# A change to a kernel

A Trainium2 kernel in Tile. Each change is traced through the code before it is run; then its result is given, and at the end why.

## The reference

~~~python
import math
import jax
import jax.numpy as jnp
from jax import lax
import numpy as np
D_MODEL = 1024
BATCH = 1
SEQ = 4096
DEPTH = 1
DEC_BATCH = 8
DEC_SEQ = 8
PAST_LEN = 4096
PAGE_SIZE = 128
HEAD_DIM = 64
ATTN_HEADS = D_MODEL // 128
KV_HEADS = max(1, ATTN_HEADS // 4)
Q_PER_KV = ATTN_HEADS // KV_HEADS
ATTN_DIM = ATTN_HEADS * HEAD_DIM
KV_DIM = KV_HEADS * HEAD_DIM
WINDOW = 128
ATTN_BLOCK = WINDOW
MEM_HEADS = 4
MEM_DIM = MEM_HEADS * HEAD_DIM
N_MEM = 256
CONV_DIM = D_MODEL - ATTN_DIM - MEM_DIM
CONV_W = 3
CONV_BUF = CONV_W - 1
MIX_DIM = CONV_DIM + ATTN_DIM + MEM_DIM
IN_DIM = 4 * CONV_DIM + 2 * ATTN_DIM + 2 * KV_DIM + 2 * MEM_DIM
RMS_EPS = 1e-6
kernel_name = "hymba_conv_swa_sink_memxattn_step"
def _rmsnorm(x, g):
    xf = x.astype(jnp.float32)
    r = lax.rsqrt(jnp.mean(xf * xf, axis=-1, keepdims=True) + RMS_EPS)
    return (xf * r).astype(x.dtype) * g
def _split_cols(z):
    sizes = (CONV_DIM, CONV_DIM, CONV_DIM, CONV_DIM,
             ATTN_DIM, KV_DIM, KV_DIM, ATTN_DIM, MEM_DIM, MEM_DIM)
    idx, acc = [], 0
    for s in sizes[:-1]:
        acc += s
        idx.append(acc)
    return jnp.split(z, idx, axis=-1)
def _sink_attend(q, k, v, sink, mask):
    s = jnp.einsum('...qkgd,...skd->...kgqs', q, k).astype(jnp.float32) * (HEAD_DIM ** -0.5)
    s = jnp.where(mask, s, -jnp.inf)
    sk = sink.astype(jnp.float32)[:, :, None]
    m = jnp.maximum(jnp.max(s, axis=-1), sk)
    p = jnp.exp(s - m[..., None])
    p = p / (jnp.sum(p, axis=-1) + jnp.exp(sk - m))[..., None]
    return jnp.einsum('...kgqs,...skd->...qkgd', p.astype(v.dtype), v)
def _window_prompt(q, k, v, sink):
    b, s = q.shape[0], q.shape[1]
    nb = s // ATTN_BLOCK
    qb = q.reshape(b, nb, ATTN_BLOCK, KV_HEADS, Q_PER_KV, HEAD_DIM)
    kb = k.reshape(b, nb, ATTN_BLOCK, KV_HEADS, HEAD_DIM)
    vb = v.reshape(b, nb, ATTN_BLOCK, KV_HEADS, HEAD_DIM)
    kk = jnp.concatenate([jnp.concatenate([jnp.zeros_like(kb[:, :1]), kb[:, :-1]], axis=1), kb], axis=2)
    vv = jnp.concatenate([jnp.concatenate([jnp.zeros_like(vb[:, :1]), vb[:, :-1]], axis=1), vb], axis=2)
    a = jnp.arange(ATTN_BLOCK)[:, None]
    j = jnp.arange(2 * ATTN_BLOCK)[None, :]
    diff = a + ATTN_BLOCK - j
    blk = jnp.arange(nb)[:, None, None]
    valid_key = (blk * ATTN_BLOCK + j[None] - ATTN_BLOCK) >= 0
    mask = (diff >= 0)[None] & (diff < WINDOW)[None] & valid_key
    o = _sink_attend(qb, kk, vv, sink, mask[None, :, None, None])
    return o.reshape(b, s, ATTN_DIM)
def _window_sample(q, k, v, buf_k, buf_v, sink):
    n, t = q.shape[0], q.shape[1]
    kk = jnp.concatenate([buf_k, k], axis=1)
    vv = jnp.concatenate([buf_v, v], axis=1)
    i = jnp.arange(t)[:, None]
    j = jnp.arange(WINDOW + t)[None, :]
    diff = i + WINDOW - j
    mask = (diff >= 0) & (diff < WINDOW)
    o = _sink_attend(q, kk, vv, sink, mask)
    return o.reshape(n, t, ATTN_DIM), kk[:, -WINDOW:], vv[:, -WINDOW:]
def _mem_attend(q, mk, mv):
    s = jnp.einsum('nthd,nmhd->nhtm', q, mk).astype(jnp.float32) * (HEAD_DIM ** -0.5)
    p = jax.nn.softmax(s, axis=-1)
    o = jnp.einsum('nhtm,nmhd->nthd', p.astype(mv.dtype), mv)
    return o.reshape(q.shape[0], q.shape[1], MEM_DIM)
def _layer(x, conv_buf, buf_k, buf_v, mem_k, mem_v, g_pre, g_post, w_in, conv_w, sink, w_out, prompt):
    n, t = x.shape[0], x.shape[1]
    h = _rmsnorm(x, g_pre)
    z = h @ w_in
    cb, cc, ch, cg, q, k, v, ag, mq, mg = _split_cols(z)
    u = cc * ch
    up = jnp.concatenate([conv_buf, u], axis=1)
    conv = conv_w[0] * up[:, 0:t] + conv_w[1] * up[:, 1:t + 1] + conv_w[2] * up[:, 2:t + 2]
    out_a = jax.nn.silu(cg) * cb * conv
    new_conv = up[:, -CONV_BUF:]
    q = q.reshape(n, t, KV_HEADS, Q_PER_KV, HEAD_DIM)
    k = k.reshape(n, t, KV_HEADS, HEAD_DIM)
    v = v.reshape(n, t, KV_HEADS, HEAD_DIM)
    sink_g = sink.reshape(KV_HEADS, Q_PER_KV)
    if prompt:
        o_b = _window_prompt(q, k, v, sink_g)
        new_k, new_v = k[:, -WINDOW:], v[:, -WINDOW:]
    else:
        o_b, new_k, new_v = _window_sample(q, k, v, buf_k, buf_v, sink_g)
    out_b = jax.nn.silu(ag) * o_b
    o_c = _mem_attend(mq.reshape(n, t, MEM_HEADS, HEAD_DIM), mem_k, mem_v)
    out_c = jax.nn.silu(mg) * o_c
    y = jnp.concatenate([out_a, out_b, out_c], axis=-1) @ w_out
    return x + _rmsnorm(y, g_post), new_conv, new_k, new_v
def setup_inputs(seed: int = 0) -> dict:
    key = jax.random.key(seed)
    ks = jax.random.split(key, 20)
    f32 = jnp.float32
    nrm = lambda k, shp, sc: jax.random.normal(k, shp, f32) * sc
    return {
        "x_prompt": nrm(ks[0], (BATCH, SEQ, D_MODEL), 1.0),
        "x_sample": nrm(ks[1], (DEC_BATCH, DEC_SEQ, D_MODEL), 1.0),
        "mem_prompt": nrm(ks[2], (BATCH, N_MEM, D_MODEL), 1.0),
        "cache_win_k": nrm(ks[3], (DEPTH, DEC_BATCH, WINDOW, KV_HEADS, HEAD_DIM), 1.0),
        "cache_win_v": nrm(ks[4], (DEPTH, DEC_BATCH, WINDOW, KV_HEADS, HEAD_DIM), 1.0),
        "state_conv": nrm(ks[5], (DEPTH, DEC_BATCH, CONV_BUF, CONV_DIM), 1.0),
        "cache_mem_k": nrm(ks[6], (DEPTH, DEC_BATCH, N_MEM, MEM_HEADS, HEAD_DIM), 1.0),
        "cache_mem_v": nrm(ks[7], (DEPTH, DEC_BATCH, N_MEM, MEM_HEADS, HEAD_DIM), 1.0),
        "norm_pre": 1.0 + nrm(ks[8], (DEPTH, D_MODEL), 0.05),
        "norm_post": 1.0 + nrm(ks[9], (DEPTH, D_MODEL), 0.05),
        "norm_mem": 1.0 + nrm(ks[10], (DEPTH, D_MODEL), 0.05),
        "w_in": nrm(ks[11], (DEPTH, D_MODEL, IN_DIM), D_MODEL ** -0.5),
        "conv_w": nrm(ks[12], (DEPTH, CONV_W, CONV_DIM), CONV_W ** -0.5),
        "attn_sinks": nrm(ks[13], (DEPTH, ATTN_HEADS), 0.5),
        "w_mem_kv": nrm(ks[14], (DEPTH, D_MODEL, 2 * MEM_DIM), D_MODEL ** -0.5),
        "w_out": nrm(ks[15], (DEPTH, MIX_DIM, D_MODEL), MIX_DIM ** -0.5),
    }
def reference(x_prompt, x_sample, mem_prompt, cache_win_k, cache_win_v, state_conv,
              cache_mem_k, cache_mem_v, norm_pre, norm_post, norm_mem, w_in, conv_w,
              attn_sinks, w_mem_kv, w_out):
    xp, xs = x_prompt, x_sample
    bp, m = mem_prompt.shape[0], mem_prompt.shape[1]
    wkp, wvp, cvp, mkp, mvp, wks, wvs, cvs = [], [], [], [], [], [], [], []
    for l in range(DEPTH):
        mkv = _rmsnorm(mem_prompt, norm_mem[l]) @ w_mem_kv[l]
        mk = mkv[..., :MEM_DIM].reshape(bp, m, MEM_HEADS, HEAD_DIM)
        mv = mkv[..., MEM_DIM:].reshape(bp, m, MEM_HEADS, HEAD_DIM)
        zero_buf = jnp.zeros((xp.shape[0], CONV_BUF, CONV_DIM), xp.dtype)
        xp, cb_p, k_p, v_p = _layer(xp, zero_buf, None, None, mk, mv, norm_pre[l], norm_post[l],
                                    w_in[l], conv_w[l], attn_sinks[l], w_out[l], True)
        xs, cb_s, k_s, v_s = _layer(xs, state_conv[l], cache_win_k[l], cache_win_v[l],
                                    cache_mem_k[l], cache_mem_v[l], norm_pre[l], norm_post[l],
                                    w_in[l], conv_w[l], attn_sinks[l], w_out[l], False)
        wkp.append(k_p); wvp.append(v_p); cvp.append(cb_p); mkp.append(mk); mvp.append(mv)
        wks.append(k_s); wvs.append(v_s); cvs.append(cb_s)
    return (xp, xs, jnp.stack(wkp), jnp.stack(wvp), jnp.stack(cvp), jnp.stack(mkp), jnp.stack(mvp),
            jnp.stack(wks), jnp.stack(wvs), jnp.stack(cvs))
_drawn_inputs = setup_inputs
def setup_inputs(seed=0):
    import zlib
    import numpy as np
    out = dict(_drawn_inputs(seed))
    spreads = {}
    factors = {'attn_sinks': 8.0}
    for name, (base, spread) in spreads.items():
        noise = np.random.default_rng([zlib.crc32(name.encode()), seed]).standard_normal(out[name].shape)
        drawn = base * np.exp(spread * noise) if base else spread * noise
        out[name] = jnp.asarray(drawn.astype(out[name].dtype))
    for name, factor in factors.items():
        out[name] = (out[name] * factor).astype(out[name].dtype)
    return out
~~~

## The kernel

This version passes the check below. Parts that the changes do not touch are left out, as marked.

~~~python
from contextlib import ExitStack
import concourse.bass as bass
import concourse.tile as tile
from concourse import mybir
from concourse.masks import make_identity
from concourse._compat import with_exitstack
F32 = mybir.dt.float32
F32R = mybir.dt.float32r
U8 = mybir.dt.uint8
AF = mybir.ActivationFunctionType
ALU = mybir.AluOpType
AX = mybir.AxisListType
P = 128
# ... lines 14 to 23 left out
CT = 256
NCH = 4096 // CT
EPS = 1e-6
SCALE = 0.125
# ... lines 28 to 35 left out
def hybrid_layer(ctx: ExitStack, tc: tile.TileContext, a: dict):
    nc = tc.nc
    TE, V, S, G, DMA = nc.tensor, nc.vector, nc.scalar, nc.gpsimd, nc.sync
    const = ctx.enter_context(tc.tile_pool(name="const", bufs=1))
    tiny = ctx.enter_context(tc.tile_pool(name="tiny", bufs=3))
    gpre = const.tile([P, KT], F32, name="gpre")
    S.dma_start(gpre, a["gpre"])
    ident = const.tile([P, P], F32, name="ident")
# ... lines 44 to 57 left out
    wa = ctx.enter_context(tc.tile_pool(name="wa", bufs=3 * NP_))
# ... lines 59 to 62 left out
    place = ctx.enter_context(tc.tile_pool(name="place", bufs=1)).tile([P, 2 * KH * HW + 32], F32, name="place")
    place = place[:, : 2 * KH * HW].rearrange("p (a k n) -> p a k n", a=2, k=KH)
    hxp = pa.enter_context(tc.tile_pool(name="hx", bufs=4))
# ... lines 66 to 69 left out
    def z_pool(where, name, w=2):
        return where.enter_context(tc.tile_pool(name=name, bufs=1))
    def open_phase(ph):
# ... lines 73 to 82 left out
        else:
            tp = [own.enter_context(tc.tile_pool(name=f"t2{n}", bufs=3)) for n in "ab"]
            z = [z_pool(own, n) for n in ("z8", "z9", "y0", "y1", "z10", "y2")]
            zp[2], zp[1] = [z[0], z[1], z[4]], [z[2], z[3], z[5]]
        if ph < 2:
            tp = own.enter_context(tc.tile_pool(name=f"t{ph}", bufs=(7, 9)[ph]))
# ... lines 89 to 110 left out
    late = []
    def flush():
        for fn in late:
# ... lines 114 to 131 left out
        copy = S.copy(w[:, 0], raw)
# ... lines 133 to 227 left out
        acc = rows[b]
# ... lines 229 to 253 left out
        in_turn(V.tensor_tensor(x, x, rb.unsqueeze(1).to_broadcast([P, KH, HW]), op=ALU.mult))
# ... lines 255 to 269 left out
    def split(src, name):
        hi = hp.tile([P, KH, XR], F32R, tag="hi", name=f"hi{name}")[:, :, :HW]
        lo = hp.tile([P, KH, XR], F32R, tag="lo", name=f"lo{name}")[:, :, :HW]
        S.copy(hi, src)
        V.tensor_tensor(lo, src, f(hi), op=ALU.subtract)
        return hi, lo
    def product(w, h, bank, first=True, last=True):
# ... lines 277 to 285 left out
        add = lambda dst, other: V.tensor_tensor(dst, c, other, op=ALU.add)
# ... lines 287 to 314 left out
        V.tensor_tensor(lo, z, f(hi), op=ALU.subtract)
# ... lines 316 to 326 left out
        S.activation(th, z, AF.Tanh, scale=0.5)
        V.scalar_tensor_tensor(th, th, 1.0, z, op0=ALU.add, op1=ALU.mult)
# ... lines 329 to 337 left out
        S.activation(th, zg, AF.Tanh, scale=0.5)
        V.scalar_tensor_tensor(zg, th, 1.0, zg, op0=ALU.add, op1=ALU.mult)
# ... lines 340 to 344 left out
        V.scalar_tensor_tensor(zg, zb, 0.5, zg, op0=ALU.mult, op1=ALU.mult)
# ... lines 346 to 359 left out
        acc = temp(f"cacc{b}_{ct}")[:, :n]
# ... lines 361 to 375 left out
    def finish(ph, b, zz, second):
        jobs = []
        for qi, pair in enumerate(PHASES[ph]):
            z, ct = zz[qi // 2][second][:, qi % 2], pair[second]
            if ct < 8:
                if not second and qi % 2:
                    jobs.append(lambda z=z, c=ct // 4: finish_conv_gate(b, c, z))
                elif second and qi % 2:
                    z1, z2 = zz[qi // 2]
                    zq = z1[:, 0], z2[:, 0], z1[:, 1], z2[:, 1]
                    jobs.append(lambda zq=zq, c=ct // 4: finish_conv(b, c, *zq))
            elif ct == 13:
                jobs.append(lambda z=z: finish_v(b, z))
            elif ct in (8, 9, 14, 15, 16, 17):
                idx = ct - 6 if ct < 12 else ct - 10
                jobs.append(lambda z=z, idx=idx: finish_gate(b, z, idx))
            else:
                idx = 0 if ct == 12 else ct - 9 if ct < 12 else ct - 15
                jobs.append(lambda z=z, idx=idx: finish_parts(b, z, idx, second))
        return jobs
    ws = {}
    hs = {}
    xs = {}
    steps = [(ph, b, p) for ph in range(3) for b in range(0 if ph else PLAIN_BLOCKS, NBLK) for p in range(NP_)]
# ... lines 400 to 431 left out
        nph, nb = (ph, b + 1) if b + 1 < NBLK else (ph + 1, 0)
# ... lines 433 to 534 left out
        for nb, o in {(0, 1): [(0, "B12")], (0, 2): [(0, "B22")], (0, 3): [(1, "B11")], (0, 4): [(1, "B21")],
                      (0, 6): [(1, "B12")], (0, 7): [(1, "B22")], (1, 2): [(2, "B11")], (1, 3): [(2, "B21")],
                      (1, 4): [(2, "B12")], (1, 5): [(2, "B22")]}.get((b, s), ()):
# ... lines 538 to 540 left out
        banks, zz[b] = {}, [[None, None], [None, None]]
# ... lines 542 to 564 left out
    S.mul(tiny.tile([P, 8], F32, tag="mx", name="table"), mhalf, 1.0)
# ... lines 566 to 568 left out
    for _ in range(9):
# ... lines 570 to 587 left out
    third = {}
    def third_start():
        keep = right.enter_context(tc.tile_pool(name="memkv", bufs=1, side="right"))
        third["mk"] = keep.tile([P, 2, 4, 256], F32R, name="mk")
        third["mkv"] = keep.tile([P, 2, 512], F32, name="mkv")
# ... lines 593 to 602 left out
        third["pre"] = right.enter_context(tc.tile_pool(name="pre", bufs=1, side="right"))
# ... lines 604 to 612 left out
        third[k] = xm, wm
# ... lines 614 to 619 left out
        tc.keep_in_program_order(S.activation(t, t, AF.Square, accum_out=mss[:, i : i + 1]))
# ... lines 621 to 626 left out
            third["acc"] = [third["ps"].tile([P, 512], F32, tag="m", name=f"mem_acc{m}") for m in range(2)]
        xm, wm = third.pop(k)
        xs, wl = (third["parts"][:, 2 * (k % 3) + i].bitcast(F32R) for i in range(2))
        xs = xs.rearrange("p (a n) -> p a n", a=2)
# ... lines 631 to 635 left out
        V.tensor_tensor(wl, wm, f(wh), op=ALU.subtract)
# ... lines 637 to 640 left out
        k, xs, wh, wl = third.pop("sum")
# ... lines 642 to 648 left out
            V.tensor_scalar(o, third["acc"][m], mss[:, 2 * m : 2 * m + 1], None, op0=ALU.mult)
            store(a["o_memk"][m * P : (m + 1) * P, :], o[:, 0:256])
            store(a["o_memv"][m * P : (m + 1) * P, :], o[:, 256:512])
    def mem_keys():
        mk, mkv = third["mk"], third["mkv"]
# ... lines 654 to 657 left out
        for hh in range(2):
# ... lines 659 to 664 left out
    def third_jobs(b, p):
        n = NP_ * (b - 1) + p
        jobs = []
        at = {4 * k // 3: k for k in range(KT)}
# ... lines 669 to 683 left out
            jobs.append(first_chunk)
        if n > 15 and third["chunk"]:
            jobs.append(third["chunk"].pop(0))
        elif n > 15 and len(chunks) == 1:
            jobs.append(lambda: chunk_load(1))
        return jobs
    def first_chunk():
        mem_stack.close()
        third["work"] = mem_stack.enter_context(tc.tile_pool(name="work", bufs=5, side="right"))
# ... lines 693 to 699 stand in the diff
    sums_at |= {(1, 1 + i): pair for i, pair in enumerate(PHASES[2])}
    sums_to = {pair: to_dram(pair) for pair in sums_at.values()}
    raws = {}
    def next_load(nph, q, o, dst=None):
        if dst is None:
            raws[q, o] = w_load(nph, q, o)
        else:
            raws[q, o] = dst
            DMA.dma_start(dst, w_raw(PHASES[nph][q], o) if o[0] == "A" else sd[PHASES[nph][q]][o])
# ... lines 709 to 722 left out
    wo, wo_raw = [[None, None] for _ in range(KT)], {}
# ... lines 724 to 730 left out
            wo_raw[j] = third["work"].tile([P, 512], F32, tag="u", name=f"wor{j}")
        DMA.dma_start(wo_raw[j], a["w_out"][k][:, 512 * h : 512 * h + 512])
    def wo_split(j):
        h, k = divmod(j, KT)
        wo[k][h] = wa.tile([P, 2, 512], F32R, tag="w", name=f"wo{k}_{h}")
        w_split(wo[k][h], wo_raw.pop(j))
    last = NBLK - 1
# ... lines 738 to 829 left out
    chunks = {}
    def open_attention():
# ... lines 832 to 836 left out
        ps = {tag: ctx.enter_context(tc.tile_pool(name=f"ps{tag}", bufs=n, space=bass.MemoryType.PSUM))
              for tag, n in (("w", 2), ("x", 1), ("z", 2))}
        vp = ctx.enter_context(tc.tile_pool(name="vp", bufs=5, side="right"))
        yp = ctx.enter_context(tc.tile_pool(name="yp", bufs=2, side="right"))
        bq = att.enter_context(tc.tile_pool(name="bq", bufs=1))
        places = {tag: att.enter_context(tc.tile_pool(name=tag, bufs=1 if tag == "yn" else 2))
                  for tag in ("sm", "p", "yn", "pt", "pv")}
        keys = att.enter_context(tc.tile_pool(name="keys", bufs=1))
        places["xpt"] = att.enter_context(tc.tile_pool(name="xpt", bufs=2))
        bp = {"k": keys, "vT": att.enter_context(tc.tile_pool(name="vT", bufs=1)), "q": bq}
        mixp = att.enter_context(tc.tile_pool(name="mixp", bufs=1))
        late = att.enter_context(tc.tile_pool(name="late", bufs=1))
# ... lines 849 to 855 left out
    def psum(tag, name):
# ... lines 857 to 860 left out
        return two_banks("x" if tag == "t" else "w", name)[:, 0]
    def two_banks(tag, name):
        return ps[tag].tile([P, 2, 512], F32, tag=tag, name=name)
    def work(shape, tag, name):
        if ps is None:
            return third["work"].tile(shape, F32, tag="u", name=name)
        return places[tag].tile(shape, F32, tag=tag, name=name)
    def both_values(o, left, right):
        n = len(left)
        for i in range(n):
            for half, steps in enumerate((left, right)):
# ... lines 872 to 877 stand in the diff
            self.t0 = NS + CT * c
            self.ts = slice(self.t0, self.t0 + CT)
        def pool(self, tag):
            return third["pre"] if self.c == 0 or self.c % 2 else bp[tag]
        def load_keys(self):
            c, t0 = self.c, self.t0
            self.kst = self.pool("k").tile([P, 4, P + CT], F32R, tag="k", name=f"kst{c}")
            lo = P if c == 0 else 0
            if c == 0:
# ... lines 887 to 891 left out
            self.vT = self.pool("vT").tile([P, CT], F32, tag="vT", name=f"vT{c}")
# ... lines 893 to 901 left out
        def load_mix(self):
            if self.c % 3 == 0:
                self.mix = place.rearrange("p a k n -> p (a k n)")[:, : KT * CT].rearrange("p (k n) -> p k n", k=KT)
            else:
                self.mix = (yp if self.c % 3 == 2 else mixp).tile([P, KT, CT], F32, tag="mix", name=f"mix{self.c}", bufs=1)
            DMA.dma_start(self.mix, md[:, :, self.ts].rearrange("k p n -> p k n"))
        def values(self, vt_prev):
            c = self.c
            self.vts = [vt_prev]
            for i in range(2):
                if c == 0:
                    vt = third["vt"] if i else third["work"].tile([P, P], F32, tag="v", name="vt0_0", bufs=1)
                else:
                    vt = vp.tile([P, P], F32, tag="v", name=f"vt{c}_{i}")
                self.vts.append(vt)
                if c == 0:
                    self.value(i, psum("t", f"vtp{c}_{i}")[:, 0:P])
# ... lines 919 to 921 left out
        def pairs(self):
            w = [self.window_pair(i) for i in range(2)]
            x = [self.cross_pair(i, [both for _, _, both in w]) for i in range(2)]
            if self.c:
                w = [(left, right, lambda: None) for left, right, _ in w]
            return [w[0], x[0], w[1], x[1]]
        def cross_pair(self, j, band_values):
            c, pts = self.c, [[], []]
            def both():
                banks = two_banks("w", f"wo{c}_{j}") if c else None
                o = banks[:, 0, CT:] if c else psum("pv", f"xo{c}_{j}")[:, :CT]
                both_values(o, *([(third["mkv"][:, kt, 256 + j * P : 256 + (j + 1) * P], pts[hh][kt]) for kt in range(2)]
                                 for hh in range(2)))
                if c:
                    band_values[j](banks[:, :, :CT])
# ... lines 937 to 955 stand in the diff
        def cross_unit(self, h, pts):
            c, nb = self.c, CT // P
            q = self.q[:, h]
            s = psum("s", f"xs{c}_{h}").rearrange("p (b k) -> p b k", b=nb)
# ... lines 960 to 966 stand in the diff
            pt = work([P, 2, CT], "xpt", f"xpt{c}_{h}")
            tt = two_banks("x", f"xt{c}_{h}") if c else None
            for kt in range(2):
                t = tt[:, kt] if c else psum("t", f"xt{c}_{h}_{kt}")
                for i in range(nb):
                    TE.transpose(t[:, i * P : (i + 1) * P], p[:, i, kt * P : (kt + 1) * P], ident)
                if c and h == 0:
                    self.value(kt, t[:, CT : CT + P])
                (S.copy if kt else V.tensor_copy)(pt[:, kt], t[:, :CT])
                pts.append(pt[:, kt])
        def window_pair(self, i):
            steps = [[], []]
            def both_halves(o):
                self.band_values(i, steps, o)
            def both():
                o = psum("pv", f"wo{self.c}_{i}")
                both_values(o, *steps)
                gate = self.mix[:, 4:8, i * P : i * P + P]
                V.tensor_tensor(gate, gate, o.rearrange("p (h q) -> p h q", h=4), op=ALU.mult)
            return *(self.window_unit(i, kvh, steps[kvh]) for kvh in range(2)), both if self.c == 0 else both_halves
        def band_values(self, i, steps, o, gated=True):
            o = o.rearrange("p a (h q) -> p a h q", h=4)
            for n in range(2):
                for kvh in range(2):
                    cs = slice(64 * kvh, 64 * kvh + 64)
                    v, p3 = steps[kvh][n]
                    TE.matmul(o[cs, n], v[:, cs], p3[:, :, 64 * n : 64 * n + 64], start=True, stop=False,
                              tile_position=(0, 64 * kvh))
            for n in range(2):
                for kvh in range(2):
                    cs, rs = slice(64 * kvh, 64 * kvh + 64), slice(64 - 64 * n, 128 - 64 * n)
                    v, p3 = steps[kvh][n]
                    TE.matmul(o[cs, 1 - n], v[rs, cs], p3[rs, :, 64 - 64 * n : 128 - 64 * n], start=False, stop=True,
                              tile_position=(64 - 64 * n, 64 * kvh))
            if gated:
                self.band_gate(i, o)
        def band_gate(self, i, o):
            gate = self.mix[:, 4:8, i * P : i * P + P].rearrange("p h (a q) -> p a h q", a=2)
            V.tensor_tensor(gate, gate, o, op=ALU.mult)
        def window_unit(self, i, kvh, steps):
            b = 2 * self.c + i
            first = b == 0
            sm = work([P, 4, P], "sm", f"sm{b}_{kvh}")
            ss = None if self.c == 0 else two_banks("w", f"ws{b}_{kvh}")
            for half in range(2):
                s = psum("s", f"ws{b}_{kvh}_{half}") if self.c == 0 else ss[:, half]
                s3 = s.rearrange("p (h k) -> p h k", h=2)
                for hh in range(2):
                    for part in range(2):
                        TE.matmul(s3[:, hh, :], self.q[:, 4 + 2 * (2 * half + hh) + kvh, i * P : i * P + P],
                                  self.kst[:, 2 * kvh + part, i * P : i * P + 2 * P], start=part == 0, stop=part == 1)
                S.copy(sm[:, 2 * half : 2 * half + 2, :], s3[:, :, P : 2 * P])
                V.copy_predicated(sm[:, 2 * half : 2 * half + 2, :], third["wmask"], third["negs"] if first else s3[:, :, 0:P])
            self.window_softmax(b, kvh, sm)
            yield 1
# ... lines 1022 to 1027 stand in the diff
            V.scalar_tensor_tensor(nm, mx, -SCALE, third["nsink"][:, 4 * kvh : 4 * kvh + 4], op0=ALU.mult, op1=ALU.min)
            es = tiny.tile([P, 4], F32, tag="es", name=f"wes{b}_{kvh}")
            V.tensor_tensor(es, nm, third["sink"][:, 4 * kvh : 4 * kvh + 4], op=ALU.add)
            S.activation(es, es, AF.Exp)
            den = tiny.tile([P, 4], F32, tag="den", name=f"wden{b}_{kvh}")
# ... lines 1033 to 1038 stand in the diff
            V.tensor_tensor(sm, sm, rd.unsqueeze(2).to_broadcast([P, 4, P]), op=ALU.mult)
        def window_transposes(self, b, kvh, sm, t, steps):
            for hh in range(4):
                TE.transpose(t[:, hh * P : (hh + 1) * P], sm[:, hh, :], ident)
            self.window_masks(b, kvh, t, steps)
        def window_masks(self, b, kvh, t, steps):
            i, first = b % 2, b == 0
            pt = work([P, 512], "pt", f"wpt{b}_{kvh}")
            S.copy(pt, t)
            p3 = pt.rearrange("p (h q) -> p h q", h=4)
            if not first:
                pv = work([P, 512], "pv", f"wpv{b}_{kvh}")
                G.affine_select(pv.rearrange("p (h q) -> p h q", h=4), p3, pattern=[[0, 4], [-1, P]], compare_op=ALU.is_gt,
                                fill=0.0, base=0, channel_multiplier=1)
                steps.append((self.vts[i], pv if self.c == 0 else pv.rearrange("p (h q) -> p h q", h=4)))
            G.affine_select(p3, p3, pattern=[[0, 4], [1, P]], compare_op=ALU.is_ge, fill=0.0, base=0, channel_multiplier=-1)
            steps.append((self.vts[i + 1], pt if self.c == 0 else p3))
        def window_scores(self, i):
            b = 2 * self.c + i
            w = [two_banks("w", f"ws{b}_{kvh}") for kvh in range(2)]
            tasks = [(kvh, j % 2, j // 2) for kvh in range(2) for j in range(4)]
# ... lines 1060 to 1082 stand in the diff
            for hh in range(2):
                q = self.q[:, 2 * i + hh]
# ... lines 1085 to 1091 stand in the diff
            for hh in range(2):
                for kt in range(2):
                    for n in range(CT // P):
                        TE.transpose(tx[:, hh, kt * CT + n * P : kt * CT + n * P + P], self.xps[hh][:, n, kt * P : kt * P + P], ident)
            for hh in range(2):
                pt = work([P, 2, CT], "xpt", f"xpt{c}_{2 * i + hh}")
                self.pts[hh] = [pt[:, kt] for kt in range(2)]
                (S.copy if hh else V.tensor_copy)(pt, tx[:, hh].rearrange("p (a n) -> p a n", a=2))
        def window_turns(self, i):
            b = 2 * self.c + i
            self.steps = [[], []]
            tw = two_banks("w", f"wt{b}")
            for kvh in range(2):
                for hh in range(4):
                    TE.transpose(tw[:, kvh, hh * P : (hh + 1) * P], self.sms[kvh][:, hh, :], ident)
# ... lines 1107 to 1118 stand in the diff
            gate = self.mix[:, 2 + i, :]
            V.tensor_tensor(gate, gate, banks[:, 0, CT:], op=ALU.mult)
    def chunk_load(c):
        if c < NCH:
            chunks[c] = Chunk(c)
            chunks[c].load_queries() if c == 2 else chunks[c].load_keys()
            chunks[c].load_keys() if c == 2 else chunks[c].load_queries()
    def transpose_to(dst, srcs, name):
        t = psum("t", name)
        off = 0
        for s_, r in srcs:
            TE.transpose(t[:r, off : off + P], s_, ident)
            off += P
        S.copy(dst, t[: srcs[0][1], :off])
# ... lines 1133 to 1135 left out
        for part, (q, k, m) in enumerate(((zs[:, 0:4], zs[:, 4:5], zs[:, 10:12]), (lo[:, 0:4], lo[:, 4:5], lo[:, 5:7]))):
# ... lines 1137 to 1143 left out
    def sample_mem(bh):
        zs, nb = third["zs"], NB // 2
        big = (bq, third["pre"])[bh].tile([P, 12, CT], F32, tag="q", name=f"sq{bh}")
        km, (p, on, pt) = big[:, 0:8].rearrange("p (a b) n -> p a b n", a=2), (big[:, i] for i in (8, 9, 10))
        qb = big[:, 11].rearrange("p (j b c) -> p j b c", j=2, b=nb)
        vm = (mixp, yp)[bh].tile([P, KT, CT], F32, tag="mix", name=f"svm{bh}", bufs=1).rearrange("p (a b) n -> p a b n", a=2)
# ... lines 1150 to 1161 left out
        for b in range(nb):
            for j in range(2):
                TE.matmul(s[32 * b : 32 * b + 32, :], qb[:, j, b, :], km[:, j, b, :], start=j == 0, stop=j == 1,
                          tile_position=(0, 32 * b))
        mx, nm, den, rd = (tiny.tile([P, 4], F32, tag=n, name=f"sm{n}{bh}") for n in ("mx", "nm", "den", "rd"))
        V.tensor_reduce(mx[:, 0:1], s, axis=AX.X, op=ALU.max)
        V.tensor_scalar(nm[:, 0:1], mx[:, 0:1], -SCALE, None, op0=ALU.mult)
        S.activation(p, s, AF.Exp, bias=nm[:, 0:1], scale=SCALE, accum_out=den[:, 0:1])
# ... lines 1170 to 1173 left out
        pt = pt.rearrange("p (a c) -> p a c", a=2)
# ... lines 1175 to 1202 left out
        msk = bp["vT"].tile([P, 4 * CT], U8, tag="vT", name="smask")[:, : 4 * 192].rearrange("p (a n) -> p a n", a=4)
# ... lines 1204 to 1213 left out
        values = third["pre"].tile([P, 4, P + CT], F32, tag="k", name="svc").rearrange("p a n -> p (a n)")
# ... lines 1215 to 1218 left out
        sms = [work([P, 4, P], "sm", f"ssm{half}").rearrange("p a n -> p (a n)")[:, : 2 * 192] for half in range(2)]
        sms = [t.rearrange("p (a n) -> p a n", a=2) for t in sms]
        sm = [sms[i // 2][:, i % 2] for i in range(4)]
# ... lines 1222 to 1237 left out
        mx = tiny.tile([P, 4], F32, tag="mx", name="swmx")
# ... lines 1239 to 1241 left out
        nm = tiny.tile([P, 4], F32, tag="nm", name="swnm")
        V.tensor_scalar(nm, mx, -SCALE, scol[:, 1:2], op0=ALU.mult, op1=ALU.min)
        es = tiny.tile([P, 4], F32, tag="es", name="swes")
        S.activation(es, nm, AF.Exp, bias=scol[:, 0:1])
        den = tiny.tile([P, 4], F32, tag="den", name="swden")
        for i in range(4):
            S.activation(sm[i], sm[i], AF.Exp, bias=nm[:, i : i + 1], scale=SCALE, accum_out=den[:, i : i + 1])
        V.tensor_tensor(den, den, es, op=ALU.add)
        rd = tiny.tile([P, 4], F32, tag="rd", name="swrd")
# ... lines 1251 to 1254 left out
        pt = work([P, 512], "pt", "swpt")
# ... lines 1256 to 1258 left out
        pt = pt.rearrange("p (a b) -> p a b", a=4)
# ... lines 1260 to 1262 left out
        TE.matmul(o, vn, ptn, start=True, stop=False)
# ... lines 1264 to 1276 left out
    class Block:
        def __init__(self, b):
            self.b, self.m = b, NS if b == 32 else P
        def load(self):
            b, m = self.b, self.m
            self.xr = yp.tile([P, D], F32, tag="xr", name=f"xr{b}")
            DMA.dma_start(self.xr[:m], a["x_s"] if b == 32 else a["x_p"][b * P : (b + 1) * P, :])
        def split(self):
            parts = lambda n: wa.tile([P, 2, 512], F32R, tag="w", name=n).rearrange("p a (b n) -> p (a b) n", n=P)
            b = self.b
            if b == 32:
                hi = mixp.tile([P, KT, CT], F32R, tag="mix", name="mh_s", bufs=1)[:, :, :P]
                S.copy(hi[:, :, 0:NS], mix_s)
                V.tensor_tensor(hi[:, :, NS:P], mix_s, f(hi[:, :, 0:NS]), op=ALU.subtract)
                self.hl = [hi]
                return
            src = chunks[b // 2].mix[:, :, (b % 2) * P : (b % 2) * P + P]
            hi, lo = parts(f"mh{b}"), parts(f"ml{b}")
            S.copy(hi, src)
            V.tensor_tensor(lo, src, f(hi), op=ALU.subtract)
            self.hl = [hi, lo]
        def run(self, last, starts):
            b, m = self.b, self.m
            yn = work([P, D], "yn", f"yn{b}")
            dst = a["o_ys"] if b == 32 else a["o_yp"][b * P : (b + 1) * P, :]
            st = tiny.tile([P, 4], F32, tag="ms", name=f"yst{b}")
            parts = [(0, 512), (512, 768), (768, D)] if last else [(0, 512), (512, D)]
            for p, (c0, c1) in enumerate(parts):
                acc = psum("z", f"y{b}_{p}")[:, : c1 - c0]
# ... lines 1306 to 1311 stand in the diff
                if m < P:
                    S.copy(yn[:m, c0:c1], acc[m : 2 * m])
                    V.tensor_tensor(acc[:m], acc[:m], yn[:m, c0:c1], op=ALU.add)
                end = last and p == 2
                if not end:
                    V.tensor_tensor(yn[:m, c0:c1], acc[:m], gpost[:m, c0:c1], op=ALU.mult)
                S.activation((psum("t", "sq") if end else acc)[:m, : c1 - c0], acc[:m], AF.Square, scale=float(D) ** -0.5, accum_out=st[:m, p : p + 1])
                if last and p == 1:
                    V.tensor_tensor(st[:m, 0:1], st[:m, 0:1], st[:m, 1:2], op=ALU.add)
# ... lines 1321 to 1330 stand in the diff
    open_attention()
    chunks[1].load_mix()
    blocks[0].load()
    blocks[1].load()
# ... lines 1335 to 1394 stand in the diff
    def late():
        if quarter[0] == 0:
            sample_tokens()
        for stage in sample_at.get(quarter[0], ()):
            next(stage, None)
        quarter[0] += 1
    turn = ExitStack()
    turn.enter_context(tc.manual_schedule(engines={mybir.EngineType.PE}))
    for i in range(31):
# ... lines 1404 to 1415 stand in the diff
    "o_convp": (2, 128, 2), "o_convs": (2, 128, 8, 2), "o_kp": (128, 128), "o_vp": (128, 128),
    "o_kn": (128, 2, 64), "o_kc": (8, 120 * 128), "o_vc": (8, 120 * 128),
}
def _layout(np, i):
    x_p = i["x_prompt"][0]
    x_s = i["x_sample"].reshape(64, 1024)
    def tr(x):
        return x.T.reshape(8, 128, -1).transpose(1, 0, 2)
    o = {}
# ... lines 1425 to 1466 left out
        nb, nt = np.arange(64) // 8, np.arange(64) % 8
# ... lines 1468 to 1505 left out
~~~

## The check

Each version is built for the chip and then run in the instruction-level simulator with its race detector on. The run must end, and the outputs must be finite and agree with the reference within bounds. A version can fail by a data race, a semaphore race, a deadlock, NaN or inf, wrong values, a read of memory that it has not written, or a refusal by the build. The simulator fills memory that was never written with NaN and refuses most reads of bytes that still belong to an earlier tile. Tile gives a tile its slot at its first write; tiles of one tag take their slots in the order in which the code first writes them, while other ready work may be reordered; a deadlock over slots is found when the kernel is built.

## Change 1, to the kernel above

~~~diff
--- before.py
+++ after.py
@@ -693,7 +693,7 @@
         chunk_load(0)
         chunk = chunks[0]
         chunk.load_mix()
-        third["chunk"] = pieces = [lambda: chunk.values(None)]
+        third["chunk"] = pieces = [lambda: None, lambda: chunk.values(None)]
         for left, right_, both in chunk.pairs():
             pieces += [lambda u=u, n=n: [next(u, None) for _ in range(n)] for n in (2, 1) for u in (left, right_)] + [both]
     sums_at = {(0, 3 + i): pair for i, pair in enumerate(PHASES[1])}
@@ -872,6 +872,10 @@
                 v, p = steps[i]
                 cs = slice(64 * half, 64 * half + 64)
                 TE.matmul(o[cs], v[:, cs], p, start=i == 0, stop=i == n - 1, tile_position=(0, 64 * half))
+    left = [lambda queued: None]
+    def finish_block(queued=False):
+        fn, left[0] = left[0], lambda queued: None
+        fn(queued)
     class Chunk:
         def __init__(self, c):
             self.c, self.rds = c, {}
@@ -937,19 +941,25 @@
                 gate = self.mix[:, 2 + j, :]
                 V.tensor_tensor(gate, gate, o, op=ALU.mult)
             return *(self.cross_unit(2 * j + hh, pts[hh]) for hh in range(2)), both
-        def cross_softmax(self, h, s, now=True):
+        def cross_maximum(self, h, s):
+            c, nb = self.c, CT // P
+            mx, nm = (tiny.tile([P, 4], F32, tag=n, name=f"x{n}{c}_{h}") for n in ("mx", "nm"))
+            V.tensor_reduce(mx[:, :nb], s, axis=AX.X, op=ALU.max)
+            V.tensor_scalar(nm[:, :nb], mx[:, :nb], -SCALE, None, op0=ALU.mult)
+            return nm
+        def cross_exps(self, h, s, nm):
             c, nb = self.c, CT // P
             p = work([P, nb, 256], "p", f"xp{c}_{h}")
-            mx, nm, den, rd = (tiny.tile([P, 4], F32, tag=n, name=f"x{n}{c}_{h}") for n in ("mx", "nm", "den", "rd"))
-            V.tensor_reduce(mx[:, :nb], s, axis=AX.X, op=ALU.max)
-            V.tensor_scalar(nm[:, :nb], mx[:, :nb], -SCALE, None, op0=ALU.mult)
+            den = self.rds[h] = tiny.tile([P, 4], F32, tag="den", name=f"xden{c}_{h}")
             for i in range(nb):
                 S.activation(p[:, i, :], s[:, i, :], AF.Exp, bias=nm[:, i : i + 1], scale=SCALE, accum_out=den[:, i : i + 1])
+            return p
+        def cross_shares(self, h, p=None):
+            nb, den = CT // P, self.rds[h]
+            rd = self.rds[h] = tiny.tile([P, 4], F32, tag="rd", name=f"xrd{self.c}_{h}")
             V.reciprocal(rd[:, :nb], den[:, :nb])
-            self.rds[h] = rd
-            if now:
+            if p is not None:
                 self.cross_factors(h, p)
-            return p
         def cross_factors(self, h, p):
             for i in range(CT // P):
                 G.tensor_scalar(p[:, i, :], p[:, i, :], self.rds[h][:, i : i + 1], 0.5, op0=ALU.mult, op1=ALU.mult)
@@ -960,7 +970,8 @@
             for i in range(nb):
                 for part in range(2):
                     TE.matmul(s[:, i, :], q[:, i * P : i * P + P], third["mk"][:, part, h, :], start=part == 0, stop=part == 1)
-            p = self.cross_softmax(h, s, False)
+            p = self.cross_exps(h, s, self.cross_maximum(h, s))
+            self.cross_shares(h)
             yield 1
             self.cross_factors(h, p)
             yield 1
@@ -1022,6 +1033,8 @@
             yield 1
             self.window_transposes(b, kvh, sm, psum("t", f"wt{b}_{kvh}"), steps)
         def window_softmax(self, b, kvh, sm):
+            self.window_shares(b, kvh, sm, *self.window_exps(b, kvh, sm))
+        def window_exps(self, b, kvh, sm):
             mx = tiny.tile([P, 4], F32, tag="mx", name=f"wmx{b}_{kvh}")
             V.tensor_reduce(mx, sm, axis=AX.X, op=ALU.max)
             nm = tiny.tile([P, 4], F32, tag="nm", name=f"wnm{b}_{kvh}")
@@ -1033,6 +1046,8 @@
             for hh in range(4):
                 S.activation(sm[:, hh, :], sm[:, hh, :], AF.Exp, bias=nm[:, hh : hh + 1], scale=SCALE,
                              accum_out=den[:, hh : hh + 1])
+            return den, es
+        def window_shares(self, b, kvh, sm, den, es):
             V.tensor_tensor(den, den, es, op=ALU.add)
             rd = tiny.tile([P, 4], F32, tag="rd", name=f"wrd{b}_{kvh}")
             V.reciprocal(rd, den)
@@ -1060,23 +1075,25 @@
             out = lambda kvh, col, bank: w[kvh][:, bank, 256 * col : 256 * col + 256]
             q = lambda kvh, col, bank: self.q[:, 4 + 2 * (2 * bank + col) + kvh, i * P : i * P + P]
             k = lambda kvh, part: self.kst[:, 2 * kvh + part, i * P : i * P + 2 * P]
-            for kvh, col, bank in sorted(tasks):
-                TE.matmul(out(kvh, col, bank), q(kvh, col, bank), k(kvh, 0), start=col == 0, stop=True, skip_group_check=col > 0)
-            for kvh, col, bank in sorted(tasks):
-                r = slice(64 * bank, 64 * bank + 64)
-                TE.matmul(out(kvh, col, bank), q(kvh, col, bank)[r], k(kvh, 1)[r], start=False, stop=True,
-                          skip_group_check=True, tile_position=(64 * bank, 0))
+            for kvh, part in ((0, 0), (1, 0), (0, 1), (1, 1)):
+                for _, col, bank in sorted(t for t in tasks if t[0] == kvh):
+                    r = slice(64 * bank, 64 * bank + 64) if part else slice(0, P)
+                    place = {"tile_position": (64 * bank, 0)} if part else {}
+                    first = part == 0 and col == 0
+                    TE.matmul(out(kvh, col, bank), q(kvh, col, bank)[r], k(kvh, part)[r], start=first, stop=True,
+                              skip_group_check=not first, **place)
             self.ws = w
         def window_probabilities(self, i):
             b, w = 2 * self.c + i, self.ws
-            self.sms = []
-            for kvh in range(2):
-                sm = work([P, 4, P], "sm", f"sm{b}_{kvh}")
+            self.sms = [work([P, 4, P], "sm", f"sm{b}_{kvh}") for kvh in range(2)]
+            for kvh, sm in enumerate(self.sms):
                 s4, sm4 = w[kvh].rearrange("p a (h k) -> p a h k", h=2), sm.rearrange("p (a h) k -> p a h k", a=2)
                 S.copy(sm4, s4[:, :, :, P : 2 * P])
                 V.copy_predicated(sm4, third["wmask"].unsqueeze(1).to_broadcast([P, 2, 2, P]), s4[:, :, :, 0:P])
-                self.window_softmax(b, kvh, sm)
-                self.sms.append(sm)
+            dens = [self.window_exps(b, kvh, sm) for kvh, sm in enumerate(self.sms)]
+            finish_block(True)
+            for kvh, sm in enumerate(self.sms):
+                self.window_shares(b, kvh, sm, *dens[kvh])
         def memory_scores(self, i):
             c, nb = self.c, CT // P
             x = two_banks("x", f"xs{c}_{i}").rearrange("p h (b k) -> p h b k", b=nb)
@@ -1085,7 +1102,10 @@
                 for n in range(nb):
                     for part in range(2):
                         TE.matmul(x[:, hh, n], q[:, n * P : n * P + P], third["mk"][:, part, 2 * i + hh, :], start=part == 0, stop=part == 1)
-            self.xps = [self.cross_softmax(2 * i + hh, x[:, hh]) for hh in range(2)]
+            nms = [self.cross_maximum(2 * i + hh, x[:, hh]) for hh in range(2)]
+            self.xps = [self.cross_exps(2 * i + hh, x[:, hh], nms[hh]) for hh in range(2)]
+            for hh in range(2):
+                self.cross_shares(2 * i + hh, self.xps[hh])
         def memory_transposes(self, i):
             c, self.pts = self.c, [[], []]
             tx = two_banks("x", f"xt{c}_{i}")
@@ -1107,12 +1127,22 @@
             for kvh in range(2):
                 self.window_masks(b, kvh, tw[:, kvh], self.steps[kvh])
         def products(self, i):
-            c = self.c
-            banks = two_banks("w", f"wo{c}_{i}")
-            o = banks[:, 0, CT:]
-            both_values(o, *([(third["mkv"][:, kt, 256 + i * P : 256 + (i + 1) * P], self.pts[hh][kt]) for kt in range(2)]
-                             for hh in range(2)))
-            self.band_values(i, self.steps, banks[:, :, :CT], gated=False)
+            banks = two_banks("x", f"wo{self.c}_{i}")
+            o = banks[:, :, :CT].rearrange("p a (h q) -> p a h q", h=4)
+            for n in range(2):
+                for kvh in range(2):
+                    cs, rs = slice(64 * kvh, 64 * kvh + 64), slice(64 - 64 * n, 128 - 64 * n)
+                    v, p3 = self.steps[kvh][n]
+                    TE.matmul(o[cs, 1 - n], v[rs, cs], p3[rs, :, 64 - 64 * n : 128 - 64 * n], start=True, stop=False,
+                              tile_position=(64 - 64 * n, 64 * kvh))
+            for n in range(2):
+                for kvh in range(2):
+                    cs = slice(64 * kvh, 64 * kvh + 64)
+                    v, p3 = self.steps[kvh][n]
+                    TE.matmul(o[cs, n], v[:, cs], p3[:, :, 64 * n : 64 * n + 64], start=False, stop=True,
+                              tile_position=(0, 64 * kvh))
+            both_values(banks[:, 0, CT:], *([(third["mkv"][:, kt, 256 + i * P : 256 + (i + 1) * P], self.pts[hh][kt]) for kt in range(2)]
+                                            for hh in range(2)))
             return banks
         def gates(self, i, banks):
             self.band_gate(i, banks[:, :, :CT].rearrange("p a (h q) -> p a h q", h=4))
@@ -1306,6 +1336,8 @@
                 j, passes = 0, 3 if m == P else 2
                 for k in range(KT):
                     starts.get((p, k), lambda: None)()
+                    if (p, k) == (0, 5):
+                        finish_block()
                     for l, r in ((0, 0), (1, 0), (0, 1)) if m == P else ((0, 0), (0, 1)):
                         TE.matmul(acc, self.hl[l][:, k], wo[k][c0 // 512][:, r, c0 % 512 : c0 % 512 + c1 - c0], start=j == 0, stop=j == passes * KT - 1)
                         j += 1
@@ -1321,10 +1353,15 @@
             p = len(parts) - 1
             V.tensor_scalar(st[:m, 3:4], st[:m, 0:1], st[:m, p : p + 1], EPS, op0=ALU.add, op1=ALU.add)
             G.tensor_tensor(st[:m, 3:4], st[:m, 3:4], mhalf[:m, 0:1], op=ALU.pow)
+            return lambda queued: self.finish(last, yn, st, acc, dst, queued)
+        def finish(self, last, yn, st, acc, dst, queued):
+            m = self.m
             if last:
                 V.tensor_tensor(yn[:m, 768:D], acc[:m], gpost[:m, 768:D], op=ALU.mult)
             for cs in (slice(0, 512), slice(512, D)) if last else (slice(0, D),):
-                V.scalar_tensor_tensor(self.xr[:m, cs], yn[:m, cs], st[:m, 3:4], self.xr[:m, cs], op0=ALU.mult, op1=ALU.add)
+                x = V.scalar_tensor_tensor(self.xr[:m, cs], yn[:m, cs], st[:m, 3:4], self.xr[:m, cs], op0=ALU.mult, op1=ALU.add)
+                if queued:
+                    tc.keep_in_program_order(x)
                 DMA.dma_start(dst[:, cs], self.xr[:m, cs])
     blocks = [Block(b) for b in (*range(31), 32, 31)]
     input_projection()
@@ -1335,60 +1372,54 @@
     gpost = third["gpost"]
     def first_half(h):
         c, i = divmod(h, 2)
+        before = (chunks[(h - 1) // 2], (h - 1) % 2) if 2 < h <= 2 * NCH else None
+        if before:
+            before[0].memory_transposes(before[1])
         if c < NCH:
             chunks[c].window_scores(i)
-        if 2 < h <= 2 * NCH:
-            chunks[(h - 1) // 2].memory_transposes((h - 1) % 2)
+        banks = before[0].products(before[1]) if before else None
+        new_v = c < NCH and i == 0
+        if new_v:
+            chunks[c].values(chunks[c - 1].vts[2])
+            banks = two_banks("x", f"vtp{c}") if banks is None else banks
+            t = [banks[:, 1, CT + n * P : CT + n * P + P] for n in range(2)]
+            for n in range(2):
+                TE.transpose(t[n], chunks[c].vT[:, n * P : n * P + P], ident)
+        soon = first_at[h] > 16 * (h - 3) + 4
+        if before and soon:
+            before[0].gates(before[1], banks)
         if c < NCH:
             chunks[c].window_probabilities(i)
-            if i == 0:
-                chunks[c].values(chunks[c - 1].vts[2])
-                chunk_load(c + 1)
-            elif c + 1 < NCH:
-                chunks[c + 1].load_mix()
+        if before and not soon:
+            before[0].gates(before[1], banks)
+        if new_v:
+            for n in range(2):
+                S.mul(chunks[c].vts[1 + n], t[n], 0.5)
+            chunk_load(c + 1)
+        elif c + 1 < NCH:
+            chunks[c + 1].load_mix()
     def second_half(h):
         c, i = divmod(h, 2)
         if c < NCH:
             chunks[c].memory_scores(i)
-        banks = None
-        if 2 < h <= 2 * NCH:
-            banks = chunks[(h - 1) // 2].products((h - 1) % 2)
-        new_v = c < NCH and i == 0
-        if new_v:
-            banks = two_banks("w", f"vtp{c}") if banks is None else banks
-            t = [banks[:, 1, CT + n * P : CT + n * P + P] for n in range(2)]
-            for n in range(2):
-                TE.transpose(t[n], chunks[c].vT[:, n * P : n * P + P], ident)
-        if c < NCH:
             chunks[c].window_turns(i)
-        if 2 < h <= 2 * NCH:
-            chunks[(h - 1) // 2].gates((h - 1) % 2, banks)
-        if new_v:
-            for n in range(2):
-                S.mul(chunks[c].vts[1 + n], t[n], 0.5)
-    EARLY = {4: (first_half, 2), 12: (second_half, 2), 14: (first_half, 3), 20: (second_half, 3), 22: (first_half, 4),
-             28: (second_half, 4), 30: (first_half, 5), 36: (second_half, 5), 38: (first_half, 6)}
-    def starts_of(b):
-        steps = {n - 16 * b: (f_, h) for n, (f_, h) in EARLY.items() if n // 16 == b}
-        if b >= 2:
-            steps |= {4: (first_half, b + 4), 12: (second_half, b + 4)} if b > 2 else {12: (second_half, b + 4)}
-        return {(n // 8, n % 8): lambda f_=f_, h=h: f_(h) for n, (f_, h) in steps.items()}
+    first_at = {2: 4, 3: 21, 4: 35, 5: 47, 6: 59, 7: 71} | {h: 16 * (h - 3) + 4 for h in range(8, 2 * NCH + 1)}
+    second_at = {2: 14, 3: 27, 4: 40, 5: 52, 6: 64, 7: 76} | {h: first_at[h] + 8 for h in range(8, 2 * NCH + 1)}
+    def starts_of(i):
+        at = [(n, lambda h=h: first_half(h)) for h, n in first_at.items()] + [(n, lambda h=h: second_half(h)) for h, n in second_at.items()]
+        if i + 1 < len(blocks) and blocks[i + 1].b != 32:
+            at.append((max(16 * i, first_at.get(i + 2, 0) + 2), blocks[i + 1].split))
+        return {(p, k): lambda now=now: [fn() for fn in now] for p in range(2) for k in range(8)
+                if (now := [fn for n, fn in at if n == 16 * i + 8 * p + k])}
     def run(i, starts):
-        def split():
-            if i + 1 < len(blocks) and blocks[i + 1].b != 32:
-                blocks[i + 1].split()
-        if i != 1:
-            split()
         if i + 2 < len(blocks):
             blocks[i + 2].load()
         if blocks[i].b == 32:
             blocks[i].split()
-        if i == 1:
-            starts[1, 4] = lambda before=starts[1, 4]: (before(), split())
-        blocks[i].run(i == len(blocks) - 1, starts)
+        left[0] = blocks[i].run(i == len(blocks) - 1, starts)
     stages = [sample_mem(0), sample_mem(1), sample_window()]
     sample_at = {}
-    for i, quarters in enumerate(((1, 3, 5, 7, 9), (8, 11, 13, 15, 16), (0, 8, 10, 12))):
+    for i, quarters in enumerate(((4, 7, 9, 11, 13), (12, 15, 16, 17, 19), (2, 12, 14, 16))):
         for n in quarters:
             sample_at.setdefault(n, []).append(stages[i])
     quarter = [0]
@@ -1404,12 +1435,15 @@
         if i == 26:
             turn.close()
         starts = starts_of(i)
-        run(i, starts | ({(p, k): late for p in range(2) for k in (1, 3)} if i >= 26 else {}))
+        for step in ((p, k) for p in range(2) for k in (1, 3)) if i >= 26 else ():
+            starts[step] = lambda before=starts.get(step, lambda: None): (before(), late())
+        run(i, starts)
     for stage in stages:
         for _ in stage:
             pass
-    run(31, {})
+    run(31, starts_of(31))
     run(32, {})
+    finish_block()
     att.close()
 _OUTS = {
     "o_yp": (4096, 1024), "o_ys": (64, 1024), "o_memk": (256, 256), "o_memv": (256, 256),
~~~

### Trace

1. Hunks in order.
   - 693: a no-op goes in front of chunk 0's pieces.
   - 872: `left` and `finish_block` are new.
   - 937 and 960: `cross_softmax` becomes `cross_maximum`, `cross_exps` and `cross_shares`; tags mx, nm, den, rd, p.
   - 1022 and 1033: `window_softmax` becomes `window_exps` plus `window_shares`.
   - 1060: the score loops are rewritten; `sms` are taken up front, and `finish_block(True)` sits between exps and shares.
   - 1085: `memory_scores` batches two heads.
   - 1107: `products` moves from PSUM tag w to x, with half-row matmuls first.
   - 1306 and 1321: a block's tail becomes `finish`, run in the next block.
   - 1335: new `first_half`/`second_half` order, tables `first_at`/`second_at`, split times and sample quarters.
   - 1404: the wrapping of `late`, starts for run(31), and a final `finish_block()`.

2. Pieces. The list held 1 + 4*(4+1) = 21 entries and now holds 22. One is popped per call with `n > 15`, and `chunk_load(1)` follows. Whether the calls suffice depends on NP_ and NBLK, which are left out. One more call is needed than before, and nothing printed says that it is missing.

3. Softmax split. In `cross_exps`, `self.rds[h]` is den; `cross_shares` reads it and then stores rd under the same key, which `cross_factors` reads. den is written by `accum_out` before the reciprocal. `memory_scores` holds two nm, two den and at most two rd in tags of 3 slots. `window_probabilities` holds two den and two es until the shares. Both fit. `cross_unit` calls `cross_shares(h)` with p None and scales after the yield, as before.

4. `window_scores`. Sorted by (kvh, col, bank), part 0 of kvh 0 and 1 is issued, then part 1. `first` holds only for part 0, col 0, so col 1 of part 0 finds the bits cleared by col 0 in its bank and overwrites; part 1 adds. Rows are `slice(0, P)` or the 64-row half at `tile_position (64*bank, 0)`. This is the old sequence. `place` is local to the method, so `load_mix` still sees the outer tile.

5. `products`. With n=0, `o[cs, 1]` gets rows 64:128 of the previous block's values with start; with n=1, `o[cs, 0]` gets rows 0:64 of the own block's. Each covers all 256 columns on partitions `cs`. The second loop adds `o[cs, 0]` from all rows of step 0 and `o[cs, 1]` from all rows of step 1. Masks: step 0 keeps key > query, so queries 64..127 only need keys 64..127; step 1 keeps key <= query, so queries 0..63 need keys 0..63. The sums are complete.

   Does a later start wipe anything? `both_values` starts in `banks[:, 0, CT:]` after the window group of bank 0 has stopped. The Trainium skill's PSUM page says that first_mm clears bits over the bank and quadrants, not data, so the finished columns stay. Its i=1 matmul finds the bits of columns 256.. set by i=0. The vT transposes go to bank 1, columns 256..511, also after that group closed.

   Row tiles: the two 64-row tiles go to different banks (rows 64.. to bank 1, rows 0.. to bank 0). The following matmuls use all rows, so the page's warning about two row tiles of one mode in one bank does not arise.

6. PSUM slots. Tag x has one slot of two banks. Order for h=8: xs(7), xt(7), wo(7), xs(8). xt waits for the exps of xs; wo waits for the two copies of xt, which need only the transposes. xs(8) comes in `second_half` and waits for the gates and, for even h, the `S.mul` of t, both traced in `first_half`. Can PE, in manual order, wait for something behind it? The gates need products and mix; the intervening `window_probabilities` need `window_scores`, which PE issues before products. No cycle. Tag w: ws0, ws1, wt, two slots; wt waits for the copy and predicated copy of ws, and the next ws waits for the mask copies of wt. At h=2 `before` is None and `two_banks("x", ...)` supplies banks.

7. Schedule. f2 4, s2 14, f3 21, s3 27, f4 35, s4 40, f5 47, s5 52, f6 59, s6 64, f7 71, s7 76, f8 84, s8 92, ..., f32 468, s32 476. The order is always f, s, f.
   - `memory_transposes` and `products` of h-1 read xps, pts and steps before half h overwrites them, even within one chunk; `sms` of h is read by `window_turns(h)`.
   - Block j is split in run j-1 at max(16(j-1), first_at[j+1]+2). For j=2, 23 follows f3 at 21; for j=3, 37 follows f4 at 35; for j=4, 49 follows f5 at 47. For j=30, 464 follows f31 at 452. Block 31, at index 32, is split at 496, after f32 at 468. So every split follows its gates.
   - `soon` is true for h=3..7 and false from 8; each path calls gates once, also for h=32, where only `before` remains.
   - `starts_of` builds lists with `now` bound in the filter before the value's default is taken, which is legal.

8. V tiles and chunk loads. vp has 5 slots: chunk c-1 uses (c-2,1), (c-1,0), (c-1,1), and two more are written by `S.mul`. `products(h)` for them comes in `first_half(h+1)`, after that write. `chunk_load(c+1)` takes slots last read by chunk c-1 in `second_half(2c-1)`, which is earlier.

9. Deferred finish. yn has one slot. Block i+1's first write to yn follows all of p=0's matmuls, and `finish_block` is called at (0,5) or earlier by `first_half`; so the last read of the old yn is traced first. A second call meets the no-op. st has 3 slots. xr has two: load(i+2) waits for the finish of i, which needs only earlier loads, and that wait existed before.

   Could `tc.keep_in_program_order(x)` on VectorE close a cycle? Its inputs (yn, st through GpSimd's pow, xr) come from the previous block. VectorE work traced before it reads the current scores and transposes, none of which needs the later gates or shares. No cycle is visible. The last block's finish runs before `att.close()`, and its acc is not reused.

10. Sample stages. Quarters 0..19 cover blocks 26..30, four each, with maximum key 19. Main halves: h=29 in block 26, h=32 in block 29.
    - `sample_mem(0)` at quarter 4 (block 27) takes bq after chunk 14's q was last read in s29, and mixp after chunk 13's mix was split in run 26.
    - `sample_mem(1)` at 12 (block 29) takes pre's q after s31, and yp's mix after block 29's split in run 28.
    - `sample_window` at 2 follows f29, the last read of chunk 14's keys, and resumes at 12, after f31 frees kst15 and s31 frees sm.

    `sample_tokens` stays at quarter 0, now before f29. Its body is left out; PE is out of manual order by then, so a slot wait there need not block f29.

11. Weighing. No fault was found. The riskiest new access is `products` in the single x slot, closed by `gates` and the `S.mul` lines being traced before `memory_scores`. The remainder of doubt lies in a slot deadlock through unseen `sample_tokens` or the kept order. The forecast is a pass.

Verdict before the run: it passes the check (chance of passing: 79 in 100).

### Result

The version gave wrong values.

~~~text
output 0 (1, 4096, 1024): relative error 4.611e-01 (under 2e-2 is asked for); farthest at (0, 2128, 453): 0.522051215171814 for -4.460529327392578
output 1 (8, 8, 1024): relative error 9.640e-07 (under 2e-2 is asked for); farthest at (2, 1, 4): -0.4045493006706238 for -0.4045559763908386
output 2 (1, 1, 128, 2, 64): relative error 6.235e-07 (under 2e-2 is asked for); farthest at (0, 0, 105, 1, 63): 1.291245698928833 for 1.2912490367889404
output 3 (1, 1, 128, 2, 64): relative error 6.251e-07 (under 2e-2 is asked for); farthest at (0, 0, 110, 1, 12): -2.6644318103790283 for -2.664435386657715
output 4 (1, 1, 2, 256): relative error 9.763e-07 (under 2e-2 is asked for); farthest at (0, 0, 0, 152): 1.5661852359771729 for 1.56618070602417
output 5 (1, 1, 256, 4, 64): relative error 4.474e-07 (under 2e-2 is asked for); farthest at (0, 0, 64, 2, 56): -2.6615395545959473 for -2.661543369293213
output 6 (1, 1, 256, 4, 64): relative error 4.494e-07 (under 2e-2 is asked for); farthest at (0, 0, 153, 0, 20): -3.298349380493164 for -3.2983455657958984
output 7 (1, 8, 128, 2, 64): relative error 1.197e-07 (under 2e-2 is asked for); farthest at (0, 1, 123, 1, 13): 2.4399683475494385 for 2.4399657249450684
output 8 (1, 8, 128, 2, 64): relative error 1.209e-07 (under 2e-2 is asked for); farthest at (0, 6, 120, 0, 18): 2.834935426712036 for 2.8349318504333496
output 9 (1, 8, 2, 256): relative error 8.913e-07 (under 2e-2 is asked for); farthest at (0, 6, 1, 225): 5.006037712097168 for 5.0060296058654785
~~~

## Trying a fix

Only output 0 is wrong, farthest at row 2128: block 16, row 80. `gates(i)` multiplies `self.mix[:, 2 + i, :]`, all 256 columns of a chunk, so even block 16 needs `gates(1)` of chunk 8, which belongs to half 17 and is issued by `first_half(18)` at 16*15+4 = 244. The new `at.append` line splits block 16 at max(240, `first_at[17]` + 2 = 230) = 240, copying an ungated row of `mix` into `hl`. Other even blocks lose the same gate. This repair puts both blocks' splits after `first_half` of the next chunk. Block 2 also needs `first_at[4]`, now 35, inside run 1, which ends at 31; 29 follows `second_at[3]` = 27 and leaves its split at 31. Moving only the split would miss block 2.

~~~diff
--- before.py
+++ after.py
@@ -1404,10 +1404,10 @@
             chunks[c].memory_scores(i)
             chunks[c].window_turns(i)
-    first_at = {2: 4, 3: 21, 4: 35, 5: 47, 6: 59, 7: 71} | {h: 16 * (h - 3) + 4 for h in range(8, 2 * NCH + 1)}
+    first_at = {2: 4, 3: 21, 4: 29, 5: 47, 6: 59, 7: 71} | {h: 16 * (h - 3) + 4 for h in range(8, 2 * NCH + 1)}
     second_at = {2: 14, 3: 27, 4: 40, 5: 52, 6: 64, 7: 76} | {h: first_at[h] + 8 for h in range(8, 2 * NCH + 1)}
     def starts_of(i):
         at = [(n, lambda h=h: first_half(h)) for h, n in first_at.items()] + [(n, lambda h=h: second_half(h)) for h, n in second_at.items()]
         if i + 1 < len(blocks) and blocks[i + 1].b != 32:
-            at.append((max(16 * i, first_at.get(i + 2, 0) + 2), blocks[i + 1].split))
+            at.append((max(16 * i, first_at[blocks[i + 1].b // 2 * 2 + 2] + 2), blocks[i + 1].split))
         return {(p, k): lambda now=now: [fn() for fn in now] for p in range(2) for k in range(8)
                 if (now := [fn for n, fn in at if n == 16 * i + 8 * p + k])}
~~~

Blocks 2, 4, 6 and 16 now split at 31, 61, 86 and 246, after halves 4, 6, 8 and 18 at 29, 59, 84 and 244, and still inside the run before their own. Block 31 stays at 496. The order of halves is unchanged. Later splits could tighten the slots of `wa`, and half 4 comes sooner after half 3, but old halves lay as close. A hidden second fault in the prompt path remains possible; a pass is likely. Chance of passing: 90 in 100.

The patched version passed the check.

The pass confirms that even blocks were split too early and that both edits together are enough; neither edit was run alone, and the patched version was not run on a chip. It cures the fault. It gives up some of the lead between an even block's split and its run, and half 4's wider spacing from half 3. "Other even blocks" means 2 to 30: chunk 0's gates run among its pieces.

## Why change 1 failed

The rule is in the code: a block may be split only after the last write to the columns of `mix` that `split` copies, and all eight rows are copied. In program order the early read is legal dataflow, so no race is reported. A chip would compute the same wrong values.

In the earlier kernel `gates` ran in `second_half(18)` at 236, before the split at the start of run 15. The change left that split at 240 and moved the gate to 244.

The trace in hindsight. Step 7 is wrong: "So every split follows its gates." It compared each block j with `first_half(j+1)`, which is enough for odd j only.

Its own list of times refutes it. Block 2 is split at 23, but half 3 is gated in f4 at 35; block 4 at 49, against f6 at 59; block 30 at 464, against f32 at 468. For an even block it checked only the first of the two halves whose gates are needed, not the last. The patched version takes the time of the last one for both blocks of a chunk.

To carry over. When a change moves the consumer of a buffer that several stages update in place, or moves one of those stages, list by row and column which stage writes each part the consumer reads, and compare its time with the latest of them. Check both parities where a stage covers two blocks.
